# A change to a kernel

A Trainium2 kernel in raw Bass for eight cores. Each change is traced through the code before it is run; then its result is given, and at the end why.

## The inputs

From the reference program:

~~~python
D_MODEL = 1024
BATCH = 8
SEQ = 4096
DEPTH = 1
HEAD_DIM = 64
N_HEADS_DIL = 8
N_HEADS_SB = 8
D_DIL = N_HEADS_DIL * HEAD_DIM
D_SB = N_HEADS_SB * HEAD_DIM
D_MIX = D_DIL + D_SB
D_IN = 3 * D_DIL + 3 * D_SB
D_FF = -(-(8 * D_MODEL) // (3 * 256)) * 256
DILATED_PAIRS = ((128, 1), (512, 4), (2048, 16))
BLOCK = 128
ROPE_THETA = 10000.0
EPS = 1e-6
def setup_inputs(seed: int = 0) -> dict:
    key = jax.random.key(seed)
    ks = jax.random.split(key, 12)
    f32 = jnp.float32
    def gain(k, n):
        return (1.0 + 0.02 * jax.random.normal(k, (DEPTH, n))).astype(f32)
    return {
        "x": jax.random.normal(ks[0], (BATCH, SEQ, D_MODEL), f32),
        "attn_norm_w": gain(ks[1], D_MODEL),
        "w_in": jax.random.normal(ks[2], (DEPTH, D_MODEL, D_IN), f32) * D_MODEL ** -0.5,
        "q_norm_w": gain(ks[3], HEAD_DIM),
        "k_norm_w": gain(ks[4], HEAD_DIM),
        "dil_out_norm_w": gain(ks[5], D_DIL),
        "sb_out_norm_w": gain(ks[6], D_SB),
        "w_out": jax.random.normal(ks[7], (DEPTH, D_MIX, D_MODEL), f32) * D_MIX ** -0.5,
        "ffn_norm_w": gain(ks[8], D_MODEL),
        "w_gate": jax.random.normal(ks[9], (DEPTH, D_MODEL, D_FF), f32) * D_MODEL ** -0.5,
        "w_up": jax.random.normal(ks[10], (DEPTH, D_MODEL, D_FF), f32) * D_MODEL ** -0.5,
        "w_down": jax.random.normal(ks[11], (DEPTH, D_FF, D_MODEL), f32) * D_FF ** -0.5,
    }
~~~

## The kernel

This version passes the check below. Parts that the changes do not touch are left out, as marked.

~~~python
from contextlib import ExitStack
import numpy as np
import concourse.bass as bass
import concourse.mybir as mybir
from concourse.bass_utils import run_bass_kernel_spmd
F32 = mybir.dt.float32
BF16 = mybir.dt.bfloat16
AF = mybir.ActivationFunctionType
ALU = mybir.AluOpType
AX = mybir.AxisListType
S = 4096
D = 1024
NB = S // 128
DFF = 2816
NFC = DFF // 128
EPS = 1e-6
NSTEP = 72
EMAX = 2.0 ** 31
def dil_steps():
    return ([(1, 0, n) for n in range(0, 32, 2)] + [(4, c, n) for c in range(4) for n in range(0, 8, 2)] +
            [(16, c, 0) for c in range(16)])
ND = 48
# ... lines 23 to 41 left out
def proj_first(t):
    a, b = [], []
    if 2 <= t < 10:
        for u in (2 * (t - 2), 2 * (t - 2) + 1):
            a += [("M", u), ("R", u)]
    if t >= 3 and t % 2 and t < 10:
        a.append(("T", (t - 3) // 2))
    if 1 <= t < 9:
        b += [("P", 2 * (t - 1)), ("P", 2 * (t - 1) + 1), ("V", t - 1)]
    return a, b
def sb_steps():
    return [(pi, G, J) for pi in range(4) for G in range(8) for J in range(2 * G + 1, -1, -1)]
def build():
    nc = bass.Bass("TRN2", target_bir_lowering=False)
    def din(name, shape):
        return nc.dram_tensor(name, list(shape), F32, kind="ExternalInput").ap()
    x_d = din("x", [S, D])
    anw_d = din("anw_bc", [128, D])
    fnw_d = din("fnw_bc", [128, D])
# ... lines 61 to 67 left out
    out_d = nc.dram_tensor("out", [S, D], F32, kind="ExternalOutput").ap()
    oA_d = nc.dram_tensor("oA_d", [4, 128, S], BF16).ap()
    es = ExitStack()
    def sb(name, shape, dt, stack=None):
        return (stack or es).enter_context(nc.sbuf_tensor(name, list(shape), dt))
    def sem(name):
        return es.enter_context(nc.semaphore(name))
    pz = es.enter_context(nc.psum_tensor("pz", [128, 2, 2, 512], F32))
    pc = es.enter_context(nc.psum_tensor("pc", [128, 2, 512], F32))
    po = es.enter_context(nc.psum_tensor("po", [128, 2, 512], F32))
    banks = [pz[:, 0, 0, :], pz[:, 0, 1, :], pz[:, 1, 0, :], pz[:, 1, 1, :],
             pc[:, 0, :], pc[:, 1, :], po[:, 0, :], po[:, 1, :]]
    bT = [b.bitcast(BF16) for b in banks]
    ident = sb("ident", [128, 128], BF16)
# ... lines 82 to 85 left out
    wcol = sb("wcol_sb", [128, 8], F32)
# ... lines 87 to 99 left out
    oB = sb("oB", [128, 4, S], BF16)
    e_x = ExitStack()
    qkvX = sb("qkvX", [128, 3, S], BF16, e_x)
    V2X = sb("V2X", [128, NB, 128], BF16, e_x)
    e_x.close()
    oA = sb("oA", [128, 4, S], BF16)
    e_att = ExitStack()
    hT = sb("hT", [128, 8, S], BF16, e_att)
    Wp = sb("Wp", [128, 8, 384], BF16, e_att)
# ... lines 109 to 133 left out
    e_f = ExitStack()
    Wd = sb("Wd", [128, NFC, D], BF16, e_f)
    Wo = sb("Wo", [128, 8, D], BF16, e_f)
    x1 = sb("x1", [128, 4, D], F32, e_f)
    h2T = sb("h2T", [128, 8, 512], BF16, e_f)
    actT = sb("actT", [128, NFC, 512], BF16, e_f)
    ring = [sb(f"ring{i}", [128, 8, 256], BF16, e_f) for i in range(3)]
    fnw = sb("fnw", [128, D], F32, e_f)
    sg = [sb(f"sg{i}", [128, 512], BF16, e_f) for i in range(2)]
    h2 = [sb(f"h2{i}", [128, D], BF16, e_f) for i in range(2)]
    junk2 = sb("junk2", [128, D], BF16, e_f)
    ss2 = sb("ss2", [128, 12], F32, e_f)
    so = [sb(f"so{g}", [128, 512], BF16, e_f) for g in range(2)]
    sot = [sb(f"sot{g}", [128, 512], BF16, e_f) for g in range(2)]
    ro = sb("ro", [128, 24], F32, e_f)
    e_f.close()
    qkv_of = [qkvX, qkvT, qkvX, qkvT]
    V2_of = [V2X, V2, V2X, V2]
    bar = sem("bar")
    w_small = sem("w_small")
# ... lines 154 to 162 left out
    p_V = sem("p_V"); d_vt = sem("d_vt"); p_T = sem("p_T"); d_vr = sem("d_vr")
    p_s = sem("p_s"); a_ex = sem("a_ex"); d_mk = sem("d_mk"); p_pv = sem("p_pv")
    a_cp = sem("a_cp"); d_ad = sem("d_ad"); a_nl = sem("a_nl"); a_ne = sem("a_ne"); d_nm = sem("d_nm")
    oA_out = [sem(f"oA_out{i}") for i in range(2)]; oA_in = sem("oA_in")
    p_pf = sem("p_pf"); a_pf = sem("a_pf"); d_pf = sem("d_pf")
    d_so = sem("d_so"); g_so = sem("g_so"); p_ms = sem("p_ms"); a_ro = sem("a_ro"); d_ro = sem("d_ro"); d_wo = sem("d_wo")
    p_v2 = sem("p_v2"); d_v2 = sem("d_v2"); p_un = sem("p_un"); a_un = sem("a_un"); d_un = sem("d_un")
    p_z = sem("p_z"); a_E = sem("a_E"); d_M = sem("d_M"); d_c = sem("d_c"); d_F = sem("d_F"); d_B = sem("d_B"); d_G = sem("d_G"); a_sp = sem("a_sp"); p_C = sem("p_C")
    a_X = sem("a_X"); d_A = sem("d_A"); p_o = sem("p_o"); d_oB = sem("d_oB")
    w_o = [sem(f"w_o{c}") for c in range(8)]; w_d = [sem("w_d0"), sem("w_d1")]
    x1_in = [sem(f"x1_in{i}") for i in range(4)]
    p_y = sem("p_y"); d_y = sem("d_y"); a_s2 = sem("a_s2"); a_sd2 = sem("a_sd2"); d_r2 = sem("d_r2")
    d_h2 = sem("d_h2"); p_t2 = sem("p_t2"); a_h2 = sem("a_h2")
    w_g = [sem(f"w_g{i}") for i in range(3)]
    p_g = sem("p_g"); p_u = sem("p_u"); a_sg = sem("a_sg"); d_act = sem("d_act")
    p_dn = sem("p_dn"); d_dn = sem("d_dn")
    o_out = [sem(f"o_out{i}") for i in range(4)]
    steps = sb_steps()
    NS = len(steps)
# ... lines 182 to 193 left out
    NU = len(units) // 3
# ... lines 195 to 207 left out
    def pbank(kind, n):
        return po[:, turn_of[(kind, n)] % 2, :]
    def ts(t):
        return slice(t * 512, (t + 1) * 512)
    def blk(t):
        return slice(t * 128, (t + 1) * 128)
    def kb2(J, b):
        return slice(J * 256 + b, J * 256 + b + 255, 2)
    def toks(r, c, n, nblk):
        lo = n * 128 * r + c
        return slice(lo, lo + (128 * nblk - 1) * r + 1, r)
    def qk_ready(g):
        p, k = g // ND, g % ND
        return 16 * p + (2 * (k // 2) + 2 if k < 16 else 16)
    def pe_program(e):
        e.wait_ge(g_mat, 4)
        def turn_free(kind, n):
            k = turn_of[(kind, n)]
            if k >= 2:
                kind2, n2 = turn[k - 2]
                e.wait_ge(left_by[kind2], n2 + 1)
        def project(use):
# ... lines 230 to 253 left out
            else:
                p, ri, g8 = n // 12, n % 12 // 4, n % 4
                r = (1, 4, 16)[ri]
                nb = NB // r
                e.wait_ge(d_vt, 8 * p + (2 * g8 + 2 if ri == 0 else 8))
                for j in range(8):
                    bl = g8 * 8 + j
# ... lines 261 to 330 left out
        nbar = 1
# ... lines 332 to 348 left out
        def last_call_done(qq):
            e.wait_ge(a_pf, 4 * qq)
            e.wait_ge(d_pf, 4 * qq)
# ... lines 352 to 390 left out
        def o(t):
# ... lines 392 to 395 left out
            if first and t:
                e.wait_ge(d_oB, run_of[t])
            for b in range(2):
                for h in range(2):
                    hs = slice(h * 64, (h + 1) * 64)
                    ins = e.matmul(po[hs, 0, q0:512], lhsT=V2_of[pi][:, 2 * J + b, hs], rhs=E2[t % 5][:, b, h, q0:512],
                                   start=first and b == 0, stop=(J == 0 and b == 1), skip_group_check=True)
            ins.then_inc(p_o, 1)
        def unit(n, half):
            pi, kind, t, by, k = units[n]
            if half == 0:
# ... lines 407 to 425 left out
        for t in range(NS + 4):
# ... lines 427 to 434 left out
            if 0 <= t - 1 < NS:
                cum(t - 1)
        e.wait_ge(a_E, NS)
        nbar += 1
        e.drain().then_inc(bar, 1)
        e.wait_ge(bar, 5 * nbar)
        ny = 0
        for t in range(8):
            if t == 0:
                e.wait_ge(d_so, 14)
            else:
                e.wait_ge(g_so, 14 * t)
            for b4 in range(4):
                for g in range(2):
                    ins = e.matmul(banks[2][:, b4 * 2 + g:b4 * 2 + g + 1], lhsT=so[g][:, blk(b4)],
                                   rhs=ones[:, 0:1], start=True, stop=True)
            ins.then_inc(p_ms, 1)
            for b4 in range(4):
                tb = t * 4 + b4
                for half in range(2):
                    for g in range(2):
                        if ny >= 2:
                            e.wait_ge(d_y, ny - 1)
                        if ny == 0:
                            e.wait_ge(d_wo, 4)
                        if ny == 1:
                            e.wait_ge(d_wo, 8)
                        for c in range(4):
                            ins = e.matmul(banks[ny % 2], lhsT=(oA, oB)[g][:, c, blk(tb)], rhs=Wo[:, g * 4 + c, ts(half)],
                                           start=(c == 0), stop=(c == 3))
                        ins.then_inc(p_y, 1)
                        ny += 1
            for b4 in range(4):
                tb = t * 4 + b4
                e.wait_ge(d_h2, tb + 1)
                if b4 == 0:
                    e.wait_ge(a_ro, t + 1)
                if tb >= 2:
                    e.wait_ge(a_h2, tb - 1)
                for c in range(8):
                    ins = e.transpose(bT[2 + tb % 2][:, blk(c)], h2[tb % 2][:, blk(c)], ident[:])
                ins.then_inc(p_t2, 1)
            e.wait_ge(a_h2, 4 * (t + 1))
            for fc in range(NFC):
                n = t * NFC + fc
                rg = n % 3
# ... lines 481 to 489 left out
                for c in range(8):
                    ins = e.matmul(banks[bg + 1], lhsT=ring[rg][:, c, 128:256], rhs=h2T[:, c, :], start=(c == 0), stop=(c == 7))
                ins.then_inc(p_u, 1)
            e.wait_ge(d_act, (t + 1) * NFC)
            if t == 0:
                e.wait_ge(w_d[0], 16)
                e.wait_ge(w_d[1], 16)
            for b4 in range(4):
                for half in range(2):
                    e.wait_ge(d_y, ny - 1)
                    for fc in range(NFC):
                        ins = e.matmul(banks[ny % 2], lhsT=actT[:, fc, blk(b4)], rhs=Wd[:, fc, ts(half)],
                                       start=(fc == 0), stop=(fc == NFC - 1))
                    ins.then_inc(p_y, 1)
                    ny += 1
    def act_program(e):
        def square(U):
            e.wait_ge(p_P, U + 1)
            e.wait_ge(d_qkw, 1)
            if U >= 3:
                e.wait_ge(p_R, U - 2)
                e.wait_ge(g_t1, U - 2)
            e.activation(out=qw[U % 3][:], in_=pbank("P", U), func=AF.Identity, scale=qkw[:, U % 2:U % 2 + 1]).then_inc(a_qw, 1)
            if U >= 2:
                e.wait_ge(p_M, U - 1)
            e.activation(out=sq[U % 2][:], in_=pbank("P", U), func=AF.Square).then_inc(a_sq, 1)
        def root(U):
            e.wait_ge(p_M, U + 1)
            if U >= 2:
                e.wait_ge(d_qk, U - 1)
            e.activation(out=rs[U % 2][:], in_=pbank("M", U), func=AF.Ln, scale=1.0 / 64, bias=EPS).then_inc(a_ln, 1)
            e.wait_ge(a_ln, U + 1)
            e.activation(out=rs[U % 2][:], in_=rs[U % 2][:], func=AF.Exp, scale=-0.5).then_inc(a_rs, 1)
        def mean_square(t):
            for b in range(4):
                tb = t * 4 + b
                e.wait_ge(x_in[tb % 8], 16 * (tb // 8 + 1))
                if tb:
                    e.wait_ge(a_ss, tb)
                e.activation(out=junk[:], in_=xs[tb % 8][:], func=AF.Square, accum_out=ssA[:, tb:tb + 1]).then_inc(a_ss, 1)
            c4 = slice(t * 4, t * 4 + 4)
            e.wait_ge(a_ss, 4 * (t + 1))
            e.activation(out=rsA[:, c4], in_=ssA[:, c4], func=AF.Ln, scale=1.0 / D, bias=EPS).then_inc(a_lnA, 1)
            e.wait_ge(a_lnA, t + 1)
            e.activation(out=rsA[:, c4], in_=rsA[:, c4], func=AF.Exp, scale=-0.5).then_inc(a_rsA, 1)
        mean_square(0)
        for t in range(11):
# ... lines 537 to 544 left out
        for g in range(4 * ND + 11):
            p, k = g // ND, g % ND
            if g < 4 * ND:
# ... lines 548 to 550 left out
                if g >= 4:
                    e.wait_ge(p_pv, g - 3)
                e.activation(out=expS[g % 4][:, :, q0:512], in_=pz[:, g % 2, :, q0:512], func=AF.Exp).then_inc(a_ex, 1)
            if p and 3 <= k < 11:
                m = 8 * (p - 1) + k - 3
# ... lines 556 to 575 left out
        nbar = 1
        e.drain().then_inc(bar, 1)
        e.wait_ge(bar, 5 * nbar)
        def proj_fm(q, dst, scale):
            for t in range(0, 8, 2):
                e.wait_ge(p_pf, 8 * q + t + 1)
                e.activation(out=qkvX[:, dst, ts(t)], in_=banks[0], func=AF.Copy, scale=scale).then_inc(a_pf, 1)
        proj_fm(0, 0, 0.125)
        proj_fm(1, 1, 1.0)
        proj_fm(2, 2, 1.0)
        def E(t):
            pi, G, J = steps[t]
            q0 = 256 if J == 2 * G + 1 else 0
            e.wait_ge(p_z, t + 1)
            if t >= 5:
                e.wait_ge(p_o, t - 4)
            e.activation(out=E2[t % 5][:, :, :, q0:512], in_=pz[:, :, :, q0:512], func=AF.Exp).then_inc(a_E, 1)
        def L(t):
            pi, G, J = steps[t]
            q0 = 256 if J == 2 * G + 1 else 0
            e.wait_ge(d_G, t + 1)
            e.activation(out=L2[t % 3][:, :, q0:512], in_=L2[t % 3][:, :, q0:512], func=AF.Ln, bias=1.0,
                         scale=1.0).then_inc(a_sp, 1)
        def X(t):
            pi, G, J = steps[t]
            q0 = 256 if J == 2 * G + 1 else 0
            e.wait_ge(p_C, t + 1)
            if t >= 2:
                e.wait_ge(d_A, 2 * (t - 1))
            e.activation(out=X2[t % 2][:, :, q0:512], in_=pc[:, :, q0:512], func=AF.Exp, scale=-1.0).then_inc(a_X, 1)
        def unit(n):
            pi, kind, t, by, k = units[n]
            if by == 0:
                e.wait_ge(p_un, n + 1)
                e.activation(out=qkv_of[pi][:, "qkv".index(kind), ts(t)], in_=po[:, 1, :], func=AF.Copy,
                             scale=0.125 if kind == "q" else 1.0).then_inc(a_un, 1)
        for t in range(NS + 2):
            if t < NS:
# ... lines 614 to 620 left out
        nbar += 1
        e.drain().then_inc(bar, 1)
        e.wait_ge(bar, 5 * nbar)
        for t in range(8):
            e.wait_ge(p_ms, t + 1)
            if t:
                e.wait_ge(d_ro, t)
            e.activation(out=ro[:, 0:8], in_=banks[2][:, 0:8], func=AF.Sqrt, scale=1.0 / 512, bias=EPS).then_inc(a_ro, 1)
            for b4 in range(4):
                tb = t * 4 + b4
                e.wait_ge(d_y, t * 24 + 4 * (b4 + 1))
                if tb:
                    e.wait_ge(a_s2, tb)
                if t:
                    e.wait_ge(d_r2, t)
                e.activation(out=junk2[:], in_=x1[:, b4, :], func=AF.Square, accum_out=ss2[:, b4:b4 + 1]).then_inc(a_s2, 1)
            e.wait_ge(a_s2, 4 * (t + 1))
            if t:
                e.wait_ge(d_r2, t)
            e.activation(out=ss2[:, 4:8], in_=ss2[:, 0:4], func=AF.Sqrt, scale=1.0 / D, bias=EPS).then_inc(a_sd2, 1)
            for b4 in range(4):
                tb = t * 4 + b4
                e.wait_ge(p_t2, tb + 1)
                if t and b4 == 0:
                    e.wait_ge(p_u, t * NFC)
                e.activation(out=h2T[:, :, blk(b4)], in_=bT[2 + tb % 2].rearrange("p (c t) -> p c t", t=128),
                             func=AF.Copy).then_inc(a_h2, 1)
            for fc in range(NFC):
                n = t * NFC + fc
                e.wait_ge(p_g, n + 1)
                if n >= 2:
                    e.wait_ge(d_act, n - 1)
                e.activation(out=sg[n % 2][:], in_=banks[4 + (n % 2) * 2], func=AF.Silu).then_inc(a_sg, 1)
    def dve_program(e):
        e.wait_ge(w_small, 48)
        e.tensor_scalar(out=qkw[:, 0:1], in0=qkw[:, 0:1], scalar1=0.125, scalar2=None, op0=ALU.mult).then_inc(d_qkw, 1)
        def sine(U):
            e.wait_ge(p_R, U + 1)
            e.wait_ge(cs_in[U // 2 % 2], 16 * (U // 4 + 1))
            e.tensor_tensor(out=t2[U % 2][:], in0=pbank("R", U), in1=cs[U // 2 % 2][:, 1, :], op=ALU.mult).then_inc(d_t2, 1)
        def rotate(U):
            p, t = U // 16, U % 16 // 2
            e.wait_ge(g_t1, U + 1)
            e.wait_ge(d_t2, U + 1)
            e.tensor_tensor(out=t1[U % 2][:], in0=t1[U % 2][:], in1=t2[U % 2][:], op=ALU.add).then_inc(d_t1, 1)
            e.wait_ge(a_rs, U + 1)
            e.wait_ge(d_t1, U + 1)
            if p >= 2 and U % 16 == 0:
                e.wait_ge(p_s, ND * (p - 1))
            e.tensor_tensor(out=qk[p % 2][:, U % 2, ts(t)], in0=t1[U % 2][:], in1=rs[U % 2][:], op=ALU.mult).then_inc(d_qk, 1)
        def v_tile(n):
            e.wait_ge(p_V, n + 1)
            if n >= 8 and n % 8 == 0:
                e.wait_ge(p_T, 12 * (n // 8))
            e.tensor_copy(out=vT[:, ts(n % 8)], in_=pbank("V", n)).then_inc(d_vt, 1)
        def v_rows(n):
            A, g8 = n // 4, n % 4
            e.wait_ge(p_T, n + 1)
            if A >= 2 and g8 == 0:
                e.wait_ge(p_pv, 16 * (A - 1))
            e.tensor_copy(out=Vr[A % 2][:, g8 * 8:(g8 + 1) * 8, :],
                          in_=pbank("T", n).bitcast(BF16).rearrange("p (j d) -> p j d", d=128)).then_inc(d_vr, 1)
        for t in range(11):
# ... lines 684 to 690 left out
            if t < 8:
                e.wait_ge(a_rsA, t + 1)
                for b in range(4):
# ... lines 694 to 696 left out
                    e.scalar_tensor_tensor(out=hn[b][:], in0=xs[tb % 8][:], scalar=rsA[:, tb:tb + 1],
                                           in1=anw[:], op0=ALU.mult, op1=ALU.mult).then_inc(d_hn, 1)
            for kind, n in behind:
                if kind == "V":
                    v_tile(n)
            if t < 8:
                for b in range(4):
                    tb = t * 4 + b
                    e.wait_ge(p_tA, tb + 1)
                    e.tensor_copy(out=hT[:, :, blk(tb)], in_=bT[b].rearrange("p (c t) -> p c t", t=128)).then_inc(d_hT, 1)
        for g in range(4 * ND + 11):
            p, k = g // ND, g % ND
# ... lines 709 to 745 left out
        nbar = 1
        e.drain().then_inc(bar, 1)
        e.wait_ge(bar, 5 * nbar)
        def proj_fm(q, dst, scale):
            for t in range(1, 8, 2):
                e.wait_ge(p_pf, 8 * q + t + 1)
                e.tensor_scalar(out=qkvX[:, dst, ts(t)], in0=banks[1], scalar1=scale, scalar2=None,
                                op0=ALU.mult).then_inc(d_pf, 1)
# ... lines 754 to 760 left out
        def store_o(t):
            pi, G, J = steps[t]
            if J == 0:
                e.wait_ge(p_o, t + 1)
                e.tensor_copy(out=oB[:, pi, ts(G)], in_=po[:, 0, :]).then_inc(d_oB, 1)
        def A(t, b):
            if not 0 <= t < NS:
                return
            pi, G, J = steps[t]
            q0 = 256 if J == 2 * G + 1 else 0
            E = E2[t % 5][:, b, :, q0:512]
            e.wait_ge(a_X, t + 1)
            e.tensor_tensor(out=E, in0=E, in1=X2[t % 2][:, :, q0:512], op=ALU.mult).then_inc(d_A, 1)
        def EG(t):
            pi, G, J = steps[t]
            q0 = 256 if J == 2 * G + 1 else 0
            E = E2[t % 5]
# ... lines 778 to 781 left out
            if J >= 2 * G:
                e.wait_ge(d_c, 2 * t + 2)
                ev = E[:, :, :, q0:q0 + 256]
                e.tensor_tensor(out=ev, in0=ev, in1=sbm[:].rearrange("p (b q) -> p b q", b=2).unsqueeze(2)
                                .to_broadcast([128, 2, 2, 256]), op=ALU.mult).then_inc(d_M, 1)
                e.wait_ge(d_M, diag_upto[t + 1])
            else:
# ... lines 789 to 791 left out
            e.tensor_scalar(out=F2[:, :, q0:512], in0=E[:, 0, :, q0:512], scalar1=1.0, scalar2=None,
                            op0=ALU.add).then_inc(d_F, 1)
            A(t - 3, 0)
            e.wait_ge(d_c, 2 * t + 2)
            e.wait_ge(d_F, t + 1)
            e.tensor_tensor(out=E[:, 1, :, q0:512], in0=F2[:, :, q0:512], in1=E[:, 1, :, q0:512],
                            op=ALU.mult).then_inc(d_B, 1)
            A(t - 3, 1)
            e.wait_ge(d_B, t + 1)
            if t >= 3:
                e.wait_ge(p_C, t - 1)
            e.tensor_tensor(out=L2[t % 3][:, :, q0:512], in0=E[:, 0, :, q0:512], in1=E[:, 1, :, q0:512],
                            op=ALU.add).then_inc(d_G, 1)
        def unit(n):
            pi, kind, t, by, k = units[n]
            if by == 1:
                e.wait_ge(p_un, n + 1)
                if kind == "T":
                    e.tensor_copy(out=V2_of[pi][:, t * 8:(t + 1) * 8, :],
                                  in_=po[:, 1, :].bitcast(BF16).rearrange("p (j d) -> p j d", d=128)).then_inc(d_un, 1)
                else:
                    e.tensor_copy(out=qkv_of[pi][:, 1, ts(t)], in_=po[:, 1, :]).then_inc(d_un, 1)
        for t in range(NS + 4):
            if t < NS:
                EG(t)
            else:
                A(t - 3, 0)
                A(t - 3, 1)
            if t >= 4:
                store_o(t - 4)
            if t - 1 in unit_at:
                unit(unit_at[t - 1])
        nbar += 1
        e.drain().then_inc(bar, 1)
        e.wait_ge(bar, 5 * nbar)
        ny = 0
        e.wait_ge(w_small, 64)
        e.wait_ge(oA_in, 64)
        for k in range(7):
            for g in range(2):
                o_t = (oA, oB)[g][:, (k + 1) // 2, 0:512]
                if k >= 2 and k % 2 == 1:
                    e.wait_ge(d_so, 2 * k - 1 + g)
                if k == 0:
                    e.tensor_tensor(out=so[g][:], in0=o_t, in1=o_t, op=ALU.mult).then_inc(d_so, 1)
                elif k % 2 == 1:
                    e.tensor_tensor(out=sot[g][:], in0=o_t, in1=o_t, op=ALU.mult).then_inc(d_so, 1)
                else:
                    e.wait_ge(d_so, 2 * k - 1 + g)
                    e.tensor_tensor(out=so[g][:], in0=so[g][:], in1=sot[g][:], op=ALU.add).then_inc(d_so, 1)
        for c in range(8):
            e.wait_ge(w_o[c], 16)
            e.tensor_scalar(out=Wo[:, c, :], in0=Wo[:, c, :], scalar1=wcol[:, c:c + 1], scalar2=None,
                            op0=ALU.mult).then_inc(d_wo, 1)
        for t in range(8):
            e.wait_ge(a_ro, t + 1)
            if t:
                e.wait_ge(d_y, t * 24 - 8)
            e.reciprocal(out=ro[:, 8:16], in_=ro[:, 0:8]).then_inc(d_ro, 1)
            e.wait_ge(d_ro, t + 1)
            for b4 in range(4):
                e.wait_ge(x1_in[b4], 16 * (t + 1))
                for half in range(2):
                    for g in range(2):
                        e.wait_ge(p_y, ny + 1)
                        if g:
                            e.wait_ge(d_y, ny)
                        e.scalar_tensor_tensor(out=x1[:, b4, ts(half)], in0=banks[ny % 2],
                                               scalar=ro[:, 8 + b4 * 2 + g:9 + b4 * 2 + g], in1=x1[:, b4, ts(half)],
                                               op0=ALU.mult, op1=ALU.add).then_inc(d_y, 1)
                        ny += 1
            e.wait_ge(a_sd2, t + 1)
            e.reciprocal(out=ss2[:, 8:12], in_=ss2[:, 4:8]).then_inc(d_r2, 1)
            e.wait_ge(d_r2, t + 1)
            for b4 in range(4):
                tb = t * 4 + b4
                if tb >= 2:
                    e.wait_ge(p_t2, tb - 1)
                e.scalar_tensor_tensor(out=h2[tb % 2][:], in0=x1[:, b4, :], scalar=ss2[:, 8 + b4:9 + b4], in1=fnw[:],
                                       op0=ALU.mult, op1=ALU.mult).then_inc(d_h2, 1)
            for fc in range(NFC):
                n = t * NFC + fc
                e.wait_ge(p_u, n + 1)
                e.wait_ge(a_sg, n + 1)
                if t and fc == 0:
                    e.wait_ge(p_y, t * 24)
                e.tensor_tensor(out=actT[:, fc, :], in0=banks[5 + (n % 2) * 2], in1=sg[n % 2][:], op=ALU.mult).then_inc(d_act, 1)
            for b4 in range(4):
                for half in range(2):
                    e.wait_ge(p_y, ny + 1)
                    e.tensor_tensor(out=x1[:, b4, ts(half)], in0=banks[ny % 2], in1=x1[:, b4, ts(half)],
                                    op=ALU.add).then_inc(d_y, 1)
                    ny += 1
    def pool_program(e):
        def keep(ap, pattern, base, cm, cmp):
            return e.affine_select(out=ap, in_=ap, pattern=pattern, base=base, channel_multiplier=cm,
                                   compare_op=cmp, fill=0.0).then_inc(c_cut, 1)
# ... lines 889 to 905 left out
        for h in (0, 64):
            e.tensor_scalar(out=rot[:, h:h + 32], in0=ident[:, h + 32:h + 64], scalar1=-1.0, scalar2=None,
                            op0=ALU.mult).then_inc(g_mat, 1)
            e.tensor_copy(out=rot[:, h + 32:h + 64], in_=ident[:, h:h + 32]).then_inc(g_mat, 1)
        e.wait_ge(g_mat, 4)
        def cosine(U):
            e.wait_ge(a_qw, U + 1)
            e.wait_ge(cs_in[U // 2 % 2], 16 * (U // 4 + 1))
            if U >= 2:
                e.wait_ge(d_qk, U - 1)
            e.tensor_tensor(out=t1[U % 2][:], in0=qw[U % 3][:], in1=cs[U // 2 % 2][:, 0, :], op=ALU.mult).then_inc(g_t1, 1)
        for U in range(16):
            cosine(U)
        for g in range(4 * ND + 12):
# ... lines 920 to 928 left out
            if p and 4 <= k < 12:
                m = 8 * (p - 1) + k - 4
                e.wait_ge(d_nm, m + 1)
                e.dma_start(out=oA_d[p - 1][:, ts(k - 4)], in_=oAt[m % 2][:]).then_inc(oA_out[m % 2], 16)
        e.wait_ge(p_V, 32)
        e.wait_ge(p_P, 64)
        e.dma_start(out=Wp[:], in_=wp_d[4].rearrange("(c p) e -> p c e", p=128)).then_inc(w_p, 16)
        nbar = 1
        e.drain().then_inc(bar, 1)
        e.wait_ge(bar, 5 * nbar)
        for pi in range(1, 4):
            if pi == 1:
# ... lines 941 to 945 left out
        for c in range(8):
            e.dma_start(out=Wo[:, c, :], in_=wout_d[blk(c), :]).then_inc(w_o[c], 16)
        for q in range(2):
            e.dma_start(out=Wd[:, q * 11:(q + 1) * 11, :],
                        in_=wd_d[q * 1408:(q + 1) * 1408, :].rearrange("(f p) d -> p f d", p=128)).then_inc(w_d[q], 16)
        e.wait_ge(oA_out[0], 16 * 16)
        e.wait_ge(oA_out[1], 16 * 16)
        e.wait_ge(p_o, 3 * NSTEP)
        for p in range(4):
            e.dma_start(out=oA[:, p, :], in_=oA_d[p]).then_inc(oA_in, 16)
        nbar += 1
        e.drain().then_inc(bar, 1)
        e.wait_ge(bar, 5 * nbar)
        for n in range(8 * NFC):
            if 3 <= n % NFC < 10 and n // NFC < 7:
                t = n // NFC + 1
                k = n % NFC - 3
                for g in range(2):
                    m = 14 * (t - 1) + 2 * k + g
                    o_t = (oA, oB)[g][:, (k + 1) // 2, ts(t)]
                    if k == 0:
                        e.wait_ge(p_ms, t)
                        e.tensor_tensor(out=so[g][:], in0=o_t, in1=o_t, op=ALU.mult).then_inc(g_so, 1)
                    elif k % 2 == 1:
                        if m >= 3:
                            e.wait_ge(g_so, m - 1)
                        e.tensor_tensor(out=sot[g][:], in0=o_t, in1=o_t, op=ALU.mult).then_inc(g_so, 1)
                    else:
                        e.wait_ge(g_so, m - 1)
                        e.tensor_tensor(out=so[g][:], in0=so[g][:], in1=sot[g][:], op=ALU.add).then_inc(g_so, 1)
            if n >= 3:
                e.wait_ge(p_u, n - 2)
            e.dma_start(out=ring[n % 3][:], in_=wgu_d[n % NFC].rearrange("p (c j) -> p c j", j=256)).then_inc(w_g[n % 3], 16)
    def sp_program(e):
        for tb in range(NB):
            if tb >= 8:
                e.wait_ge(d_hn, tb - 7)
            e.dma_start(out=xs[tb % 8][:], in_=x_d[blk(tb), :]).then_inc(x_in[tb % 8], 16)
            if tb == 3:
                e.dma_start(out=anw[:], in_=anw_d).then_inc(w_small, 16)
                e.dma_start(out=wcol[:], in_=wcol_d).then_inc(w_small, 16)
                e.dma_start(out=qkw[:], in_=qkw_d).then_inc(w_small, 16)
                for T in range(2):
                    e.dma_start(out=cs[T][:], in_=rope_d[:, :, ts(T)]).then_inc(cs_in[T], 16)
            if tb % 4 == 3 and tb >= 16:
                T = tb // 4 - 2
                e.wait_ge(g_t1, 2 * (T - 1))
                e.wait_ge(d_t2, 2 * (T - 1))
                e.dma_start(out=cs[T % 2][:], in_=rope_d[:, :, ts(T % 8)]).then_inc(cs_in[T % 2], 16)
        for T in range(6, 32):
            e.wait_ge(g_t1, 2 * (T - 1))
            e.wait_ge(d_t2, 2 * (T - 1))
            e.dma_start(out=cs[T % 2][:], in_=rope_d[:, :, ts(T % 8)]).then_inc(cs_in[T % 2], 16)
        for nbar in (1, 2):
            e.drain().then_inc(bar, 1)
            e.wait_ge(bar, 5 * nbar)
        e.dma_start(out=fnw[:], in_=fnw_d).then_inc(w_small, 16)
        for t in range(8):
            for b4 in range(4):
                tb = t * 4 + b4
                if t:
                    e.wait_ge(o_out[b4], 16 * t)
                e.dma_start(out=x1[:, b4, :], in_=x_d[blk(tb), :]).then_inc(x1_in[b4], 16)
            for b4 in range(4):
                tb = t * 4 + b4
                e.wait_ge(d_y, t * 24 + 16 + 2 * (b4 + 1))
                e.dma_start(out=out_d[blk(tb), :], in_=x1[:, b4, :]).then_inc(o_out[b4], 16)
        for b4 in range(4):
            e.wait_ge(o_out[b4], 16 * 8)
    with nc.Block() as block:
        @block.tensor
        def _(e):
            pe_program(e)
        @block.scalar
        def _(e):
            act_program(e)
        @block.vector
        def _(e):
            dve_program(e)
        @block.gpsimd
        def _(e):
            pool_program(e)
        @block.sync
        def _(e):
            sp_program(e)
    es.close()
    return nc
def make_inputs(x, attn_norm_w, w_in, q_norm_w, k_norm_w, dil_out_norm_w, sb_out_norm_w,
# ... lines 1034 to 1054 left out
    rope = np.stack([np.tile(np.cos(ang).T, (4, 1)), np.tile(np.sin(ang).T, (4, 1))], axis=1).astype(f)
# ... lines 1056 to 1068 left out
_NC_CACHE = {}
def kernel(**inputs):
    in_maps = make_inputs(**inputs)
    if "nc" not in _NC_CACHE:
        _NC_CACHE["nc"] = build()
    nc = _NC_CACHE["nc"]
    res = run_bass_kernel_spmd(nc, in_maps, core_ids=list(range(8)))
    return np.stack([np.asarray(r["out"], np.float32) for r in res.results], axis=0)
~~~

## The check

Each version is built for the chip and then run in the instruction-level simulator with its race detector on. The run must end, and the outputs must be finite and agree with the reference within bounds. A version can fail by a data race, a semaphore race, a deadlock, NaN or inf, wrong values, a read of memory that it has not written, or a refusal by the build. The simulator fills memory that was never written with NaN and refuses most reads of bytes that still belong to an earlier tile.

## Change 1, to the kernel above

~~~diff
--- before.py
+++ after.py
@@ -102,7 +102,11 @@
     qkvX = sb("qkvX", [128, 3, S], BF16, e_x)
     V2X = sb("V2X", [128, NB, 128], BF16, e_x)
     e_x.close()
-    oA = sb("oA", [128, 4, S], BF16)
+    xf0 = sb("xf0", [128, 4, D], F32)
+    oAr = [sb(f"oAr{i}", [128, 4, 512], BF16) for i in range(2)]
+    so = [sb(f"so{g}", [128, 512], BF16) for g in range(2)]
+    sot = [sb(f"sot{g}", [128, 512], BF16) for g in range(2)]
+    fnw = sb("fnw", [128, D], F32)
     e_att = ExitStack()
     hT = sb("hT", [128, 8, S], BF16, e_att)
     Wp = sb("Wp", [128, 8, 384], BF16, e_att)
@@ -134,17 +138,14 @@
     e_f = ExitStack()
     Wd = sb("Wd", [128, NFC, D], BF16, e_f)
     Wo = sb("Wo", [128, 8, D], BF16, e_f)
-    x1 = sb("x1", [128, 4, D], F32, e_f)
+    x1 = [xf0, sb("xf1", [128, 4, D], F32, e_f)]
     h2T = sb("h2T", [128, 8, 512], BF16, e_f)
     actT = sb("actT", [128, NFC, 512], BF16, e_f)
     ring = [sb(f"ring{i}", [128, 8, 256], BF16, e_f) for i in range(3)]
-    fnw = sb("fnw", [128, D], F32, e_f)
     sg = [sb(f"sg{i}", [128, 512], BF16, e_f) for i in range(2)]
-    h2 = [sb(f"h2{i}", [128, D], BF16, e_f) for i in range(2)]
+    h2 = [sb(f"h2{i}", [128, D], BF16, e_f) for i in range(4)]
     junk2 = sb("junk2", [128, D], BF16, e_f)
     ss2 = sb("ss2", [128, 12], F32, e_f)
-    so = [sb(f"so{g}", [128, 512], BF16, e_f) for g in range(2)]
-    sot = [sb(f"sot{g}", [128, 512], BF16, e_f) for g in range(2)]
     ro = sb("ro", [128, 24], F32, e_f)
     e_f.close()
     qkv_of = [qkvX, qkvT, qkvX, qkvT]
@@ -163,14 +164,14 @@
     p_V = sem("p_V"); d_vt = sem("d_vt"); p_T = sem("p_T"); d_vr = sem("d_vr")
     p_s = sem("p_s"); a_ex = sem("a_ex"); d_mk = sem("d_mk"); p_pv = sem("p_pv")
     a_cp = sem("a_cp"); d_ad = sem("d_ad"); a_nl = sem("a_nl"); a_ne = sem("a_ne"); d_nm = sem("d_nm")
-    oA_out = [sem(f"oA_out{i}") for i in range(2)]; oA_in = sem("oA_in")
+    oA_out = [sem(f"oA_out{i}") for i in range(2)]; oA_in = [sem(f"oA_in{i}") for i in range(2)]; w_fnw = sem("w_fnw")
     p_pf = sem("p_pf"); a_pf = sem("a_pf"); d_pf = sem("d_pf")
-    d_so = sem("d_so"); g_so = sem("g_so"); p_ms = sem("p_ms"); a_ro = sem("a_ro"); d_ro = sem("d_ro"); d_wo = sem("d_wo")
+    g_so = sem("g_so"); p_ms = sem("p_ms"); a_ro = sem("a_ro"); d_ro = sem("d_ro"); d_wo = sem("d_wo")
     p_v2 = sem("p_v2"); d_v2 = sem("d_v2"); p_un = sem("p_un"); a_un = sem("a_un"); d_un = sem("d_un")
     p_z = sem("p_z"); a_E = sem("a_E"); d_M = sem("d_M"); d_c = sem("d_c"); d_F = sem("d_F"); d_B = sem("d_B"); d_G = sem("d_G"); a_sp = sem("a_sp"); p_C = sem("p_C")
     a_X = sem("a_X"); d_A = sem("d_A"); p_o = sem("p_o"); d_oB = sem("d_oB")
     w_o = [sem(f"w_o{c}") for c in range(8)]; w_d = [sem("w_d0"), sem("w_d1")]
-    x1_in = [sem(f"x1_in{i}") for i in range(4)]
+    x1_in = [[sem(f"x1_in{i}_{b4}") for b4 in range(4)] for i in range(2)]
     p_y = sem("p_y"); d_y = sem("d_y"); a_s2 = sem("a_s2"); a_sd2 = sem("a_sd2"); d_r2 = sem("d_r2")
     d_h2 = sem("d_h2"); p_t2 = sem("p_t2"); a_h2 = sem("a_h2")
     w_g = [sem(f"w_g{i}") for i in range(3)]
@@ -213,6 +214,8 @@
         return slice(t * 128, (t + 1) * 128)
     def kb2(J, b):
         return slice(J * 256 + b, J * 256 + b + 255, 2)
+    def wo_end(t):
+        return 24 * t + 8 if t else 16
     def toks(r, c, n, nblk):
         lo = n * 128 * r + c
         return slice(lo, lo + (128 * nblk - 1) * r + 1, r)
@@ -439,31 +442,28 @@
         e.drain().then_inc(bar, 1)
         e.wait_ge(bar, 5 * nbar)
         ny = 0
-        for t in range(8):
+        def out_proj(t):
+            nonlocal ny
+            e.wait_ge(g_so, 14 * (t + 1))
             if t == 0:
-                e.wait_ge(d_so, 14)
-            else:
-                e.wait_ge(g_so, 14 * t)
+                e.wait_ge(d_wo, 8)
             for b4 in range(4):
                 for g in range(2):
                     ins = e.matmul(banks[2][:, b4 * 2 + g:b4 * 2 + g + 1], lhsT=so[g][:, blk(b4)],
                                    rhs=ones[:, 0:1], start=True, stop=True)
             ins.then_inc(p_ms, 1)
             for b4 in range(4):
-                tb = t * 4 + b4
                 for half in range(2):
                     for g in range(2):
                         if ny >= 2:
                             e.wait_ge(d_y, ny - 1)
-                        if ny == 0:
-                            e.wait_ge(d_wo, 4)
-                        if ny == 1:
-                            e.wait_ge(d_wo, 8)
                         for c in range(4):
-                            ins = e.matmul(banks[ny % 2], lhsT=(oA, oB)[g][:, c, blk(tb)], rhs=Wo[:, g * 4 + c, ts(half)],
+                            o_t = oB[:, c, blk(t * 4 + b4)] if g else oAr[t % 2][:, c, blk(b4)]
+                            ins = e.matmul(banks[ny % 2], lhsT=o_t, rhs=Wo[:, g * 4 + c, ts(half)],
                                            start=(c == 0), stop=(c == 3))
                         ins.then_inc(p_y, 1)
                         ny += 1
+        def turn_h(t):
             for b4 in range(4):
                 tb = t * 4 + b4
                 e.wait_ge(d_h2, tb + 1)
@@ -472,8 +472,11 @@
                 if tb >= 2:
                     e.wait_ge(a_h2, tb - 1)
                 for c in range(8):
-                    ins = e.transpose(bT[2 + tb % 2][:, blk(c)], h2[tb % 2][:, blk(c)], ident[:])
+                    ins = e.transpose(bT[2 + tb % 2][:, blk(c)], h2[b4][:, blk(c)], ident[:])
                 ins.then_inc(p_t2, 1)
+        out_proj(0)
+        turn_h(0)
+        for t in range(8):
             e.wait_ge(a_h2, 4 * (t + 1))
             for fc in range(NFC):
                 n = t * NFC + fc
@@ -490,11 +493,15 @@
                 for c in range(8):
                     ins = e.matmul(banks[bg + 1], lhsT=ring[rg][:, c, 128:256], rhs=h2T[:, c, :], start=(c == 0), stop=(c == 7))
                 ins.then_inc(p_u, 1)
+            if t < 7:
+                out_proj(t + 1)
             e.wait_ge(d_act, (t + 1) * NFC)
             if t == 0:
                 e.wait_ge(w_d[0], 16)
                 e.wait_ge(w_d[1], 16)
             for b4 in range(4):
+                if b4 == 3 and t < 7:
+                    turn_h(t + 1)
                 for half in range(2):
                     e.wait_ge(d_y, ny - 1)
                     for fc in range(NFC):
@@ -621,19 +628,19 @@
         nbar += 1
         e.drain().then_inc(bar, 1)
         e.wait_ge(bar, 5 * nbar)
-        for t in range(8):
+        def norm(t):
             e.wait_ge(p_ms, t + 1)
             if t:
                 e.wait_ge(d_ro, t)
             e.activation(out=ro[:, 0:8], in_=banks[2][:, 0:8], func=AF.Sqrt, scale=1.0 / 512, bias=EPS).then_inc(a_ro, 1)
             for b4 in range(4):
                 tb = t * 4 + b4
-                e.wait_ge(d_y, t * 24 + 4 * (b4 + 1))
+                e.wait_ge(d_y, wo_end(t) - 12 + 4 * b4)
                 if tb:
                     e.wait_ge(a_s2, tb)
                 if t:
                     e.wait_ge(d_r2, t)
-                e.activation(out=junk2[:], in_=x1[:, b4, :], func=AF.Square, accum_out=ss2[:, b4:b4 + 1]).then_inc(a_s2, 1)
+                e.activation(out=junk2[:], in_=x1[t % 2][:, b4, :], func=AF.Square, accum_out=ss2[:, b4:b4 + 1]).then_inc(a_s2, 1)
             e.wait_ge(a_s2, 4 * (t + 1))
             if t:
                 e.wait_ge(d_r2, t)
@@ -645,12 +652,16 @@
                     e.wait_ge(p_u, t * NFC)
                 e.activation(out=h2T[:, :, blk(b4)], in_=bT[2 + tb % 2].rearrange("p (c t) -> p c t", t=128),
                              func=AF.Copy).then_inc(a_h2, 1)
+        norm(0)
+        for t in range(8):
             for fc in range(NFC):
                 n = t * NFC + fc
                 e.wait_ge(p_g, n + 1)
                 if n >= 2:
                     e.wait_ge(d_act, n - 1)
                 e.activation(out=sg[n % 2][:], in_=banks[4 + (n % 2) * 2], func=AF.Silu).then_inc(a_sg, 1)
+            if t < 7:
+                norm(t + 1)
     def dve_program(e):
         e.wait_ge(w_small, 48)
         e.tensor_scalar(out=qkw[:, 0:1], in0=qkw[:, 0:1], scalar1=0.125, scalar2=None, op0=ALU.mult).then_inc(d_qkw, 1)
@@ -817,6 +828,10 @@
             else:
                 A(t - 3, 0)
                 A(t - 3, 1)
+                for c in (2 * (t - NS), 2 * (t - NS) + 1):
+                    e.wait_ge(w_o[c], 16)
+                    e.tensor_scalar(out=Wo[:, c, :], in0=Wo[:, c, :], scalar1=wcol[:, c:c + 1], scalar2=None,
+                                    op0=ALU.mult).then_inc(d_wo, 1)
             if t >= 4:
                 store_o(t - 4)
             if t - 1 in unit_at:
@@ -825,63 +840,55 @@
         e.drain().then_inc(bar, 1)
         e.wait_ge(bar, 5 * nbar)
         ny = 0
-        e.wait_ge(w_small, 64)
-        e.wait_ge(oA_in, 64)
-        for k in range(7):
-            for g in range(2):
-                o_t = (oA, oB)[g][:, (k + 1) // 2, 0:512]
-                if k >= 2 and k % 2 == 1:
-                    e.wait_ge(d_so, 2 * k - 1 + g)
-                if k == 0:
-                    e.tensor_tensor(out=so[g][:], in0=o_t, in1=o_t, op=ALU.mult).then_inc(d_so, 1)
-                elif k % 2 == 1:
-                    e.tensor_tensor(out=sot[g][:], in0=o_t, in1=o_t, op=ALU.mult).then_inc(d_so, 1)
-                else:
-                    e.wait_ge(d_so, 2 * k - 1 + g)
-                    e.tensor_tensor(out=so[g][:], in0=so[g][:], in1=sot[g][:], op=ALU.add).then_inc(d_so, 1)
-        for c in range(8):
-            e.wait_ge(w_o[c], 16)
-            e.tensor_scalar(out=Wo[:, c, :], in0=Wo[:, c, :], scalar1=wcol[:, c:c + 1], scalar2=None,
-                            op0=ALU.mult).then_inc(d_wo, 1)
-        for t in range(8):
+        def add_out(t):
+            nonlocal ny
             e.wait_ge(a_ro, t + 1)
             if t:
-                e.wait_ge(d_y, t * 24 - 8)
+                e.wait_ge(d_y, wo_end(t - 1))
             e.reciprocal(out=ro[:, 8:16], in_=ro[:, 0:8]).then_inc(d_ro, 1)
             e.wait_ge(d_ro, t + 1)
             for b4 in range(4):
-                e.wait_ge(x1_in[b4], 16 * (t + 1))
+                e.wait_ge(x1_in[t % 2][b4], 16 * (t // 2 + 1))
                 for half in range(2):
                     for g in range(2):
                         e.wait_ge(p_y, ny + 1)
                         if g:
                             e.wait_ge(d_y, ny)
-                        e.scalar_tensor_tensor(out=x1[:, b4, ts(half)], in0=banks[ny % 2],
-                                               scalar=ro[:, 8 + b4 * 2 + g:9 + b4 * 2 + g], in1=x1[:, b4, ts(half)],
+                        e.scalar_tensor_tensor(out=x1[t % 2][:, b4, ts(half)], in0=banks[ny % 2],
+                                               scalar=ro[:, 8 + b4 * 2 + g:9 + b4 * 2 + g], in1=x1[t % 2][:, b4, ts(half)],
                                                op0=ALU.mult, op1=ALU.add).then_inc(d_y, 1)
                         ny += 1
             e.wait_ge(a_sd2, t + 1)
             e.reciprocal(out=ss2[:, 8:12], in_=ss2[:, 4:8]).then_inc(d_r2, 1)
             e.wait_ge(d_r2, t + 1)
-            for b4 in range(4):
-                tb = t * 4 + b4
-                if tb >= 2:
-                    e.wait_ge(p_t2, tb - 1)
-                e.scalar_tensor_tensor(out=h2[tb % 2][:], in0=x1[:, b4, :], scalar=ss2[:, 8 + b4:9 + b4], in1=fnw[:],
-                                       op0=ALU.mult, op1=ALU.mult).then_inc(d_h2, 1)
+        def norm_x(t, b4):
+            if t:
+                e.wait_ge(p_t2, t * 4 + b4 - 3)
+            e.scalar_tensor_tensor(out=h2[b4][:], in0=x1[t % 2][:, b4, :], scalar=ss2[:, 8 + b4:9 + b4], in1=fnw[:],
+                                   op0=ALU.mult, op1=ALU.mult).then_inc(d_h2, 1)
+        e.wait_ge(w_fnw, 16)
+        add_out(0)
+        for b4 in range(4):
+            norm_x(0, b4)
+        for t in range(8):
             for fc in range(NFC):
                 n = t * NFC + fc
                 e.wait_ge(p_u, n + 1)
                 e.wait_ge(a_sg, n + 1)
                 if t and fc == 0:
-                    e.wait_ge(p_y, t * 24)
+                    e.wait_ge(p_y, wo_end(t) + 8)
                 e.tensor_tensor(out=actT[:, fc, :], in0=banks[5 + (n % 2) * 2], in1=sg[n % 2][:], op=ALU.mult).then_inc(d_act, 1)
-            for b4 in range(4):
-                for half in range(2):
-                    e.wait_ge(p_y, ny + 1)
-                    e.tensor_tensor(out=x1[:, b4, ts(half)], in0=banks[ny % 2], in1=x1[:, b4, ts(half)],
-                                    op=ALU.add).then_inc(d_y, 1)
-                    ny += 1
+            if t < 7:
+                add_out(t + 1)
+                norm_x(t + 1, 0)
+                norm_x(t + 1, 1)
+            for k in range(8):
+                e.wait_ge(p_y, ny + 1)
+                x_t = x1[t % 2][:, k // 2, ts(k % 2)]
+                e.tensor_tensor(out=x_t, in0=banks[ny % 2], in1=x_t, op=ALU.add).then_inc(d_y, 1)
+                ny += 1
+                if t < 7 and k < 2:
+                    norm_x(t + 1, 2 + k)
     def pool_program(e):
         def keep(ap, pattern, base, cm, cmp):
             return e.affine_select(out=ap, in_=ap, pattern=pattern, base=base, channel_multiplier=cm,
@@ -948,31 +955,34 @@
         for q in range(2):
             e.dma_start(out=Wd[:, q * 11:(q + 1) * 11, :],
                         in_=wd_d[q * 1408:(q + 1) * 1408, :].rearrange("(f p) d -> p f d", p=128)).then_inc(w_d[q], 16)
-        e.wait_ge(oA_out[0], 16 * 16)
-        e.wait_ge(oA_out[1], 16 * 16)
-        e.wait_ge(p_o, 3 * NSTEP)
-        for p in range(4):
-            e.dma_start(out=oA[:, p, :], in_=oA_d[p]).then_inc(oA_in, 16)
+        def squares(t, k):
+            for g in range(2):
+                m = 14 * t + 2 * k + g
+                o_t = oB[:, (k + 1) // 2, ts(t)] if g else oAr[t % 2][:, (k + 1) // 2, :]
+                if k == 0:
+                    if t:
+                        e.wait_ge(p_ms, t)
+                    e.tensor_tensor(out=so[g][:], in0=o_t, in1=o_t, op=ALU.mult).then_inc(g_so, 1)
+                elif k % 2 == 1:
+                    if m >= 3:
+                        e.wait_ge(g_so, m - 1)
+                    e.tensor_tensor(out=sot[g][:], in0=o_t, in1=o_t, op=ALU.mult).then_inc(g_so, 1)
+                else:
+                    e.wait_ge(g_so, m - 1)
+                    e.tensor_tensor(out=so[g][:], in0=so[g][:], in1=sot[g][:], op=ALU.add).then_inc(g_so, 1)
+        e.wait_ge(oA_in[0], 16)
+        e.wait_ge(d_oB, 25)
+        for k in range(7):
+            squares(0, k)
         nbar += 1
         e.drain().then_inc(bar, 1)
         e.wait_ge(bar, 5 * nbar)
         for n in range(8 * NFC):
             if 3 <= n % NFC < 10 and n // NFC < 7:
                 t = n // NFC + 1
-                k = n % NFC - 3
-                for g in range(2):
-                    m = 14 * (t - 1) + 2 * k + g
-                    o_t = (oA, oB)[g][:, (k + 1) // 2, ts(t)]
-                    if k == 0:
-                        e.wait_ge(p_ms, t)
-                        e.tensor_tensor(out=so[g][:], in0=o_t, in1=o_t, op=ALU.mult).then_inc(g_so, 1)
-                    elif k % 2 == 1:
-                        if m >= 3:
-                            e.wait_ge(g_so, m - 1)
-                        e.tensor_tensor(out=sot[g][:], in0=o_t, in1=o_t, op=ALU.mult).then_inc(g_so, 1)
-                    else:
-                        e.wait_ge(g_so, m - 1)
-                        e.tensor_tensor(out=so[g][:], in0=so[g][:], in1=sot[g][:], op=ALU.add).then_inc(g_so, 1)
+                if n % NFC == 3:
+                    e.wait_ge(oA_in[t % 2], 16 * (t // 2 + 1))
+                squares(t, n % NFC - 3)
             if n >= 3:
                 e.wait_ge(p_u, n - 2)
             e.dma_start(out=ring[n % 3][:], in_=wgu_d[n % NFC].rearrange("p (c j) -> p c j", j=256)).then_inc(w_g[n % 3], 16)
@@ -996,20 +1006,34 @@
             e.wait_ge(g_t1, 2 * (T - 1))
             e.wait_ge(d_t2, 2 * (T - 1))
             e.dma_start(out=cs[T % 2][:], in_=rope_d[:, :, ts(T % 8)]).then_inc(cs_in[T % 2], 16)
-        for nbar in (1, 2):
-            e.drain().then_inc(bar, 1)
-            e.wait_ge(bar, 5 * nbar)
-        e.dma_start(out=fnw[:], in_=fnw_d).then_inc(w_small, 16)
+        nbar = 1
+        e.drain().then_inc(bar, 1)
+        e.wait_ge(bar, 5 * nbar)
+        e.wait_ge(oA_out[0], 16 * 16)
+        e.wait_ge(oA_out[1], 16 * 16)
+        e.wait_ge(p_o, 3 * NSTEP)
+        for t in range(2):
+            e.dma_start(out=oAr[t][:], in_=oA_d[:, :, ts(t)].rearrange("c p t -> p c t")).then_inc(oA_in[t], 16)
+        e.dma_start(out=fnw[:], in_=fnw_d).then_inc(w_fnw, 16)
+        for b4 in range(4):
+            e.dma_start(out=x1[0][:, b4, :], in_=x_d[blk(b4), :]).then_inc(x1_in[0][b4], 16)
+        nbar += 1
+        e.drain().then_inc(bar, 1)
+        e.wait_ge(bar, 5 * nbar)
+        for b4 in range(4):
+            e.dma_start(out=x1[1][:, b4, :], in_=x_d[blk(4 + b4), :]).then_inc(x1_in[1][b4], 16)
         for t in range(8):
+            if t < 6:
+                e.wait_ge(p_y, wo_end(t))
+                e.dma_start(out=oAr[t % 2][:], in_=oA_d[:, :, ts(t + 2)].rearrange("c p t -> p c t")).then_inc(oA_in[t % 2], 16)
             for b4 in range(4):
                 tb = t * 4 + b4
-                if t:
-                    e.wait_ge(o_out[b4], 16 * t)
-                e.dma_start(out=x1[:, b4, :], in_=x_d[blk(tb), :]).then_inc(x1_in[b4], 16)
-            for b4 in range(4):
-                tb = t * 4 + b4
-                e.wait_ge(d_y, t * 24 + 16 + 2 * (b4 + 1))
-                e.dma_start(out=out_d[blk(tb), :], in_=x1[:, b4, :]).then_inc(o_out[b4], 16)
+                e.wait_ge(d_y, (wo_end(t + 1) if t < 7 else wo_end(t) + 8) + 2 * (b4 + 1))
+                e.dma_start(out=out_d[blk(tb), :], in_=x1[t % 2][:, b4, :]).then_inc(o_out[b4], 16)
+            if t < 6:
+                for b4 in range(4):
+                    e.wait_ge(o_out[b4], 16 * (t + 1))
+                    e.dma_start(out=x1[t % 2][:, b4, :], in_=x_d[blk((t + 2) * 4 + b4), :]).then_inc(x1_in[t % 2][b4], 16)
         for b4 in range(4):
             e.wait_ge(o_out[b4], 16 * 8)
     with nc.Block() as block:
~~~

### Trace

1. Hunks in order.
- Allocation: `oA` goes; `xf0`, `oAr`, `so`, `sot`, `fnw` take its place under `e_att`.
- `e_f`: `x1` becomes `[xf0, xf1]`, `fnw/so/sot` leave, `h2` grows to four.
- Semaphores: `oA_in` becomes two, `w_fnw` is new, `d_so` goes, `x1_in` becomes 2x4. `wo_end(t)` is new.
- PE: `out_proj(t+1)` moves before down-projection t, and `turn_h(t+1)` before its last block.
- ACT: `norm(t+1)` follows the Silu loop of t.
- DVE: Wo scaling moves before barrier 2; `add_out` and the first two `norm_x` move ahead of the down adds, the other two between them.
- Pool: all squares, tile 0 before barrier 2.
- SP: loads oAr, fnw and x1[0] before barrier 2, then refills slots.

2. Space. The old oA takes 4·4096·2 = 32768 bytes per partition. The new block is xf0 16384 + oAr 2·4096 + so 2048 + sot 2048 + fnw 4096 = 32768. So e_att and e_f start where they did. In e_f, xf1 replaces x1 at the same offset, fnw, so and sot remove 8192, and h2 adds 4096, a net fall of 4096. Space closes, and Wd, Wo, h2T, actT and ring keep their offsets.

3. What does the new block lie over? `e_x.close()` frees qkvX (24576) and V2X (8192), which fill those 32768 bytes. xf0 covers the q and k planes of qkvX, oAr the v plane, so/sot/fnw V2X. Both serve pi 0 and 2 by `qkv_of` and `V2_of`. Each pi has sum(2G+2) = 72 steps, so SP's `e.wait_ge(p_o, 3 * NSTEP)` means step 215 has finished its PE reads. pi 3 uses qkvT and V2. Earlier ACT and DVE writers fed those PE reads. Every early SP load follows this wait. Pool's so and sot writes follow `e.wait_ge(oA_in[0], 16)` and `e.wait_ge(d_oB, 25)`, both later than it. xf1 is loaded only after barrier 2.

4. Is oB for tile 0 complete at d_oB 25? `store_o` increments once per (pi, G): 24 for pi 0 to 2, and the 25th is pi 3, G 0. `(k + 1) // 2` runs 0,1,1,2,2,3,3, so slices 0 to 3 of the first 512 columns are read, all stored by then. Later stores hit other columns.

5. Can the early phase lock? Pool waits for SP's load (needs PE step 215) and DVE's 25th store. DVE's new Wo loop runs at t = NS..NS+3, c = 0..7, and waits `w_o[c]`, which Pool's earlier instructions issue. The waits gating those loads (941-945) are left out. SP waits oA_out at 256 each, 16 stores per slot. Each engine still adds one `bar` per barrier. wcol was covered by DVE's opening `w_small, 48`. No cycle appears.

6. The y order on PE: out_proj(0) 0-15, out_proj(1) 16-31, down(0) 32-39, out_proj(2) 40-55, down(1) 56-63, ..., out_proj(7) 160-175, down(6) 176-183, down(7) 184-191. `wo_end` gives 16, 32, 56, 176, matching. DVE consumes in the same order: add_out(t+1), then eight down adds. PE's `d_y >= ny - 1` frees bank ny % 2 each time.

7. Does turn_h inside the down loop lock? For t = 0, PE does y 32-37, then needs d_h2 up to 8. DVE issues norm_x(1,0) and (1,1), add k=0 (p_y 33), norm_x(1,2), add k=1 (p_y 34), norm_x(1,3). PE's y 34 needs d_y 33, which comes after norm_x(1,1); that needs a_sd2 at 2, from ACT norm(1), whose squares need d_y 20..32. All of these precede it. ACT then copies as p_t2 rises. For t = 7 no turn_h remains, so it closes.

8. Bank 2 is shared by the ms matmuls, the Sqrt and the transposes. PE transposes after `a_ro >= t+1`; the next ms comes after gates t, which waited `a_h2 >= 4(t+1)`. The PSUM page of the Trainium skill makes two engines on one bank and quadrant an error even at different columns; these waits separate all of them. Gates stay in banks 4-7; lines 481-489 are left out.

9. h2 and h2T. norm_x waits p_t2 >= 4t+b4-3; the prior transpose of h2[b4] has index 4(t-1)+b4, so that count is exact. h2T is rewritten after `p_u >= t*NFC`, meaning the prior tile's gate readers are done. actT fc 0 waits p_y wo_end(t)+8: for t=1, 40, the end of down(0). Exact.

10. oAr reuse. SP loads tile t+2 after p_y wo_end(t), so PE has read slot t%2; PE began after g_so 14(t+1), so Pool had read it too. Pool for tile t waits oA_in 16(t//2+1): t=2 gives 32, t=7 gives 64, four loads per slot. PE gets the DMA data through Pool's wait and g_so. Could it lock? Tile 3's squares sit at n=47; SP's load needs d_y 40 and p_y 32, both before gates 2, so no.

11. so and sot, with m = 14t+2k+g. The sot write waits m-1, past any earlier add that read it (index m-2 for k=3 and 5, m-4 for k=1 after tile 0); the add waits m-1, past the sot write at m-2. so at k=0 waits p_ms t, the PE read of the prior tile. The GPSIMD page warns that consecutive Pool instructions do not order different cores; these operands keep their partitions and waits stand between dependents. All operands are SBUF, legal there.

12. x1 slots. The store of tile t, b4=0 waits wo_end(t+1)+2: t=0 gives 34, the two down adds on b4 0. For t=7, 184+2(b4+1) ends at 192. Refill waits o_out 16(t+1); ACT's squares and DVE's norm_x precede those adds. x1_in counts 16(t//2+1) per slot and b4. Stores of tiles 6 and 7 may overlap on one o_out[b4], but the only remaining wait is the total 128, which needs both.

13. DVE read-after-write. The DVE page says the drain does not protect it. norm_x reads x1 after a_sd2, behind ACT's `d_y >= wo_end(t)`; the reciprocals are followed by d_ro and d_r2 waits; ro[8:16] is rewritten after d_y wo_end(t-1): 16 at ny=16, 32 at ny=40. fnw is held by w_fnw 16. ro[0:8] and ss2[0:8] rewrites wait d_ro and d_r2.

14. No fault was found on any schedule. The riskiest new access is the early load into the qkvX/V2X bytes, closed by `e.wait_ge(p_o, 3 * NSTEP)`; next is the interleaved PE/DVE order, closed by the counts of step 7. The forecast is a pass, with residual doubt in the left-out gates.

Verdict before the run: it passes the check (chance of passing: 88 in 100).

### Result

The version passed the check. It also gave the right result on a Trainium2 chip.

## Why change 1 passed

A near version failed with a semaphore race:

~~~text
SemaphoreRace: DVE (I-28782) waits for semaphore $188 x1_in0 >= 16, which can be met by SP (I-31028) (incremented it to 16) and also by SP (I-31034) (incremented it to 32): on hardware the wait may pass after either.
~~~

From that version to this one:

~~~diff
--- before.py
+++ after.py
@@ -172,5 +172,5 @@
     a_X = sem("a_X"); d_A = sem("d_A"); p_o = sem("p_o"); d_oB = sem("d_oB")
     w_o = [sem(f"w_o{c}") for c in range(8)]; w_d = [sem("w_d0"), sem("w_d1")]
-    x1_in = [sem(f"x1_in{i}") for i in range(4)]
+    x1_in = [[sem(f"x1_in{i}_{b4}") for b4 in range(4)] for i in range(2)]
     p_y = sem("p_y"); d_y = sem("d_y"); a_s2 = sem("a_s2"); a_sd2 = sem("a_sd2"); d_r2 = sem("d_r2")
     d_h2 = sem("d_h2"); p_t2 = sem("p_t2"); a_h2 = sem("a_h2")
@@ -849,5 +849,5 @@
             e.wait_ge(d_ro, t + 1)
             for b4 in range(4):
-                e.wait_ge(x1_in[b4], 16 * (t + 1))
+                e.wait_ge(x1_in[t % 2][b4], 16 * (t // 2 + 1))
                 for half in range(2):
                     for g in range(2):
@@ -1017,10 +1017,10 @@
         e.dma_start(out=fnw[:], in_=fnw_d).then_inc(w_fnw, 16)
         for b4 in range(4):
-            e.dma_start(out=x1[0][:, b4, :], in_=x_d[blk(b4), :]).then_inc(x1_in[b4], 16)
+            e.dma_start(out=x1[0][:, b4, :], in_=x_d[blk(b4), :]).then_inc(x1_in[0][b4], 16)
         nbar += 1
         e.drain().then_inc(bar, 1)
         e.wait_ge(bar, 5 * nbar)
         for b4 in range(4):
-            e.dma_start(out=x1[1][:, b4, :], in_=x_d[blk(4 + b4), :]).then_inc(x1_in[b4], 16)
+            e.dma_start(out=x1[1][:, b4, :], in_=x_d[blk(4 + b4), :]).then_inc(x1_in[1][b4], 16)
         for t in range(8):
             if t < 6:
@@ -1034,5 +1034,5 @@
                 for b4 in range(4):
                     e.wait_ge(o_out[b4], 16 * (t + 1))
-                    e.dma_start(out=x1[t % 2][:, b4, :], in_=x_d[blk((t + 2) * 4 + b4), :]).then_inc(x1_in[b4], 16)
+                    e.dma_start(out=x1[t % 2][:, b4, :], in_=x_d[blk((t + 2) * 4 + b4), :]).then_inc(x1_in[t % 2][b4], 16)
         for b4 in range(4):
             e.wait_ge(o_out[b4], 16 * 8)
~~~

The change keeps two residual tiles in flight: SP loads `x1[0]` before barrier 2 and `x1[1]` straight after it, and the barrier waits for no x1 load. DVE's `add_out(0)` then waits 16 before it reads `x1[0]`. This is where it could most easily have broken.

In the near version both loads increment `x1_in[b4]`. The message names DVE's wait on `x1_in0 >= 16` and two SP increments, to 16 and to 32. Only the b4 = 0 loads increment that semaphore, and SP issues tile 0's first and tile 1's second, so these are the two. Nothing orders the second after the wait or after the first's increment. The rule comes from the message. The Trainium skill's DMA page agrees and goes further: when two DMAs in flight share a semaphore, early engine completions of one can fill the other's count. That effect was not run for the near version.

Here `x1_in[t % 2][b4]` counts one slot. A slot's next load follows `e.wait_ge(o_out[b4], 16 * (t + 1))`, after a store gated by `d_y`: for tile 0, b4 = 0, that is 34, which DVE reaches only after its wait for 16. Tile 2's increment to 32 therefore cannot meet it.

The kernel before the change had one x1 buffer; each reload waited `o_out[b4]` at `16 * t`, so one semaphore per b4 sufficed.

The trace in hindsight. The forecast was right. Step 12 was decisive, but only in part: it counts 16(t//2+1) per slot and b4 and notes that the refill waits o_out 16(t+1). It never asks what two loads in flight would do to a shared semaphore, the fault the near version had. Step 14 instead names the early load into the qkvX/V2X bytes as the riskiest access; its wait is real.

Steps 5 and 8 rest partly on left-out lines: the waits gating the Wo loads, and the bank of the gate matmuls. The passing run settles both for the simulator, and the correct chip result adds one run without a fault.

To carry over. When a change double-buffers a DMA destination, check that no wait on its completion semaphore can be met by one load and also by another: here, a semaphore per slot, with the slot's next load ordered after the wait for the previous one or after the previous one's completion.
